# A change to a kernel

A Trainium2 kernel in Tile. Each change is traced through the code before it is run; then its result is given, and at the end why.

## The inputs

From the reference program:

~~~python
D_MODEL = 2048
BATCH = 1
SEQ = 256
DEPTH = 1
D_FF = 5632
FFN_RES_SCALE = 0.5
FOURIER_WIDTH = D_MODEL // 2
FOURIER_GROUPS = 4
FOURIER_GROUP_DIM = FOURIER_WIDTH // FOURIER_GROUPS
LRU_WIDTH = D_MODEL // 2
LRU_HEADS = 8
LRU_HEAD_DIM = LRU_WIDTH // LRU_HEADS
LRU_C = 8.0
N_DIRECTIONS = 2
CONV_WIDTH = 4
CONV_PAD_LEFT = 2
CONV_PAD_RIGHT = CONV_WIDTH - 1 - CONV_PAD_LEFT
N_BRANCHES = 2
IN_WIDTH = FOURIER_WIDTH + 2 * LRU_WIDTH + N_BRANCHES * D_MODEL
RMS_EPS = 1e-6
kernel_name = 'hybrid_fnet_rglru_macaron_encoder'
_drawn_inputs = setup_inputs
def setup_inputs(seed: int = 0) -> dict:
    key = jax.random.key(seed)
    ks = jax.random.split(key, 24)
    L, D, F = DEPTH, D_MODEL, D_FF
    H, Hd = LRU_HEADS, LRU_HEAD_DIM
    def nrm(k, shape, fan_in):
        return jax.random.normal(k, shape, jnp.float32) * (fan_in ** -0.5)
    def gain(k, shape):
        return 1.0 + 0.01 * jax.random.normal(k, shape, jnp.float32)
    def bias(k, shape):
        return 0.01 * jax.random.normal(k, shape, jnp.float32)
    a_c = jax.random.uniform(ks[14], (L, N_DIRECTIONS, H, Hd), jnp.float32, 0.9, 0.999)
    s_lam = a_c ** (1.0 / LRU_C)
    lru_lambda = jnp.log(s_lam) - jnp.log1p(-s_lam)
    return {
        'x': jax.random.normal(ks[0], (BATCH, SEQ, D), jnp.float32),
        'ffn1_norm': gain(ks[1], (L, D)),
        'ffn1_w_gate': nrm(ks[2], (L, D, F), D),
        'ffn1_w_up': nrm(ks[3], (L, D, F), D),
        'ffn1_w_down': nrm(ks[4], (L, F, D), F),
        'mix_norm': gain(ks[5], (L, D)),
        'w_in': nrm(ks[6], (L, D, IN_WIDTH), D),
        'b_gates': bias(ks[7], (L, N_BRANCHES, D)),
        'conv_w': nrm(ks[8], (L, CONV_WIDTH, LRU_WIDTH), CONV_WIDTH),
        'conv_b': bias(ks[9], (L, LRU_WIDTH)),
        'lru_wa': nrm(ks[10], (L, N_DIRECTIONS, H, Hd, Hd), Hd),
        'lru_ba': bias(ks[11], (L, N_DIRECTIONS, H, Hd)),
        'lru_wx': nrm(ks[12], (L, N_DIRECTIONS, H, Hd, Hd), Hd),
        'lru_bx': bias(ks[13], (L, N_DIRECTIONS, H, Hd)),
        'lru_lambda': lru_lambda,
        'proj_a': nrm(ks[15], (L, FOURIER_WIDTH, D), FOURIER_WIDTH),
        'proj_b': nrm(ks[16], (L, LRU_WIDTH, D), LRU_WIDTH),
        'w_out': nrm(ks[17], (L, D, D), D),
        'ffn2_norm': gain(ks[18], (L, D)),
        'ffn2_w_gate': nrm(ks[19], (L, D, F), D),
        'ffn2_w_up': nrm(ks[20], (L, D, F), D),
        'ffn2_w_down': nrm(ks[21], (L, F, D), F),
        'final_norm': gain(ks[22], (D,)),
    }
def setup_inputs(seed=0):
    import zlib
    import numpy as np
    out = dict(_drawn_inputs(seed))
    spreads = {}
    factors = {'ffn1_norm': 8.0,
     'mix_norm': 23.437,
     'b_gates': 46.238,
     'lru_ba': 64.0,
     'lru_bx': 53.038,
     'ffn2_norm': 63.893,
     'final_norm': 32.016,
     'conv_b': 8.0}
    for name, (base, spread) in spreads.items():
        noise = np.random.default_rng([zlib.crc32(name.encode()), seed]).standard_normal(out[name].shape)
        drawn = base * np.exp(spread * noise) if base else spread * noise
        out[name] = __import__('jax').numpy.asarray(drawn.astype(out[name].dtype))
    for name, factor in factors.items():
        out[name] = (out[name] * factor).astype(out[name].dtype)
    return out
~~~

## The kernel

This version passes the check below.

~~~python
from contextlib import ExitStack
import concourse.bass as bass
import concourse.tile as tile
from concourse import mybir
from concourse._compat import with_exitstack
F32 = mybir.dt.float32
F32R = mybir.dt.float32r
AF = mybir.ActivationFunctionType
ALU = mybir.AluOpType
P = 128
T = 256
D = 2048
F = 5632
KD = D // P
KF = F // P
NH = 8
EPS = 1e-6
CH = 16
PC = 8
WARM = 10
X_AFTER = {1: 4, 2: 8, 4: 12}
HT = 130
NB = F // 512
SPLIT = [0] + [3, 4] * 5
GROUPS_DN = [(2, 4)] + [(1, KF)] * (KD // 2 - 2)
def pair_order(s):
    rest, seven = list(range(s, 8)), list(range(s))
    out = [rest.pop(0)]
    while rest or seven:
        if len(rest) > len(seven) + 1 or not seven:
            out.append(rest.pop(0))
        else:
            out.append(seven.pop(0))
            if rest:
                out.append(rest.pop(0))
    return out
C_G1, C_GM, C_G2, C_GF = 0, 16, 32, 48
C_BG = 64
C_CW = 96
C_CB = 128
C_BA = 136
C_BX = 152
C_LAM = 168
NPAR = 184
@with_exitstack
def encoder_kernel(ctx: ExitStack, tc, xT, par, tab, gu1, dn1, win, gates_w, proj, wout, gu2, dn2, eye, outT):
    nc = tc.nc
    ACT, DVE, PE, SP = nc.scalar, nc.vector, nc.tensor, nc.sync
    no_sync = mybir.DependencyInfo(mybir.DependencyClass.NoSync, mybir.DependencyReason.DATA)
    def traced():
        return nc.cur_bb.bb.instructions
    def keep_order(start):
        last = {}
        for i in traced()[start:]:
            if i.engine in last:
                tc.add_manual_dep(i, last[i.engine].name, no_sync, reason="the program's order")
            last[i.engine] = i
    const = ctx.enter_context(tc.tile_pool(name="const", bufs=1))
    wraw = ctx.enter_context(tc.tile_pool(name="wraw", bufs=3))
    unit = ctx.enter_context(tc.tile_pool(name="unit", bufs=35))
    wspl = ctx.enter_context(tc.tile_pool(name="wspl", bufs=8))
    work = ctx.enter_context(tc.tile_pool(name="work", bufs=2))
    psum = ctx.enter_context(tc.tile_pool(name="psum", bufs=4, space=bass.MemoryType.PSUM))
    dram = ctx.enter_context(tc.tile_pool(name="dram", bufs=1, space=bass.MemoryType.DRAM))
    pr = const.tile([P, NPAR], F32, name="pr")
    ones = const.tile([P, P], F32, name="ones")
    DVE.memset(ones, 1.0)
    sp8 = const.tile([P, 16], F32, name="sp8")
    nsp8 = const.tile([P, 16], F32, name="nsp8")
    ACT.copy(sp8, ones[:, 0:16])
    ident = const.tile([P, P], F32, name="ident")
    def unit_tile(dt, shape=(P, 2, 512), name="u"):
        return unit.tile(list(shape), dt, tag="u", name=name)
    class Residual:
        def __init__(self):
            self.new()
        def new(self):
            self.tiles = [unit_tile(F32, (P, 4, T), name="x") for _ in range(KD // 4)]
        def __getitem__(self, key):
            p, k, t = key
            if isinstance(k, int):
                return self.tiles[k // 4][p, k % 4, t]
            assert k.start // 4 == (k.stop - 1) // 4
            return self.tiles[k.start // 4][p, k.start % 4:k.start % 4 + k.stop - k.start, t]
        def put(self, to):
            for i, t in enumerate(self.tiles):
                SP.dma_start(to[:, 4 * i:4 * i + 4, :], t)
        def get(self, src):
            self.new()
            for i, t in enumerate(self.tiles):
                SP.dma_start(t, src[:, 4 * i:4 * i + 4, :])
    x = Residual()
    def new_ps():
        return psum.tile([P, 2, 512], F32, tag="ps", name="ps")
    def col(c):
        return pr[:, c:c + 1]
    warm = new_ps()
    for i in range(WARM):
        PE.matmul(warm[:, 0, 0:P], lhsT=ones, rhs=ones, start=True, stop=True)
    streams = [("gu1", gu1), ("dn1", dn1), ("win", win), ("gates", gates_w), ("proj", proj), ("wout", wout),
               ("gu2", gu2), ("dn2", dn2)]
    chunks, items, first_item = [], [], {}
    for nm, ap in streams:
        first_item[nm] = len(items)
        for c in range(ap.shape[0]):
            if nm in ("gu1", "gu2"):
                blk, n = divmod(c, 8)
                seven = pair_order(SPLIT[blk])[n] < SPLIT[blk]
                items.append((len(chunks), "seven" if seven else "eight" if SPLIT[blk] else "plain"))
            else:
                items += [(len(chunks), h) for h in range(CH // PC)]
            chunks.append(ap[c])
    raws, pieces = {}, {}
    st = {"load": 0, "prep": 0}
    def load_upto(c):
        while st["load"] <= min(c, len(chunks) - 1):
            r = wraw.tile([P, CH * P], F32, tag="raw", name="raw")
            if st["load"] == 0:
                SP.dma_start(pr[:, 0:C_BG], par[:, 0:C_BG])
                SP.dma_start(x[:, 0:2, :], xT[:, 0:2, :])
                SP.dma_start(r[:, 0:4 * P], chunks[0][:, 0:4 * P])
                SP.dma_start(x[:, 2:4, :], xT[:, 2:4, :])
                SP.dma_start(r[:, 4 * P:8 * P], chunks[0][:, 4 * P:8 * P])
                SP.dma_start(r[:, 8 * P:16 * P], chunks[0][:, 8 * P:16 * P])
            elif st["load"] <= 4:
                c = st["load"]
                half = CH * P // 2
                SP.dma_start(r[:, 0:half], chunks[c][:, 0:half])
                SP.dma_start(r[:, half:], chunks[c][:, half:])
                if c in X_AFTER:
                    k = X_AFTER[c]
                    SP.dma_start(x[:, k:k + 4, :], xT[:, k:k + 4, :])
                if c == 4:
                    SP.dma_start(pr[:, C_BG:], par[:, C_BG:])
            else:
                SP.dma_start(r, chunks[st["load"]])
            raws[st["load"]] = r
            st["load"] += 1
    def hi_lo(src, cuts=((0, 2),), pool=None):
        hi, lo = ((pool or wspl).tile([P, 2, 512], F32R, tag="u" if pool else "w", name=n) for n in ("whi", "wlo"))
        for a, b in cuts:
            ACT.copy(hi[:, a:b, :], src[:, a:b, :])
            DVE.tensor_tensor(lo[:, a:b, :], src[:, a:b, :], hi[:, a:b, :].bitcast(F32), ALU.subtract)
        return hi, lo
    def prep_eight(r, first, pool=None):
        out = {}
        for i, names in ((0, ("B12", "B11")), (2, ("B21", "B22"))):
            hi, lo = hi_lo(r[:, i:i + 2, :], ((0, 1), (1, 2)) if first and i == 0 else ((0, 2),), pool)
            for k, n in enumerate(names):
                out[n] = (hi[:, k, :], lo[:, k, :])
        return out
    def prep_seven(r, out):
        b13, b22, t24h, t13h = (unit_tile(F32R, name=n) for n in ("bh", "b22", "t24h", "t13h"))
        t13, t24 = unit_tile(F32, name="t13"), unit_tile(F32, name="t24")
        ACT.copy(b13, r[:, 1:3, :])
        ACT.copy(b22[:, 0, :], r[:, 3, :])
        DVE.tensor_tensor(t13, r[:, 0:4:3, :], r[:, 1::-1, :], ALU.subtract)
        DVE.tensor_tensor(t24[:, 0, :], r[:, 3, :], t13[:, 0, :], ALU.subtract)
        DVE.tensor_tensor(t24[:, 1, :], r[:, 2, :], t24[:, 0, :], ALU.subtract)
        out["B22"] = (b22[:, 0, :], b22[:, 1, :])
        def rest():
            ACT.copy(t24h, t24)
            ACT.copy(t13h, t13)
            DVE.tensor_tensor(b22[:, 1, :], r[:, 3, :], b22[:, 0, :].bitcast(F32), ALU.subtract)
            for names, src, hi in ((("B11", "B21"), r[:, 1:3, :], b13), (("T2", "T4"), t24, t24h), (("T1", "T3"), t13, t13h)):
                lo = unit_tile(F32R, name="lo")
                DVE.tensor_tensor(lo, src, hi.bitcast(F32), ALU.subtract)
                for k, n in enumerate(names):
                    out[n] = (hi[:, k, :], lo[:, k, :])
        return rest
    def prep_upto(q, between=None):
        while st["prep"] <= min(q, len(items) - 1):
            i = st["prep"]
            c, kind = items[i]
            load_upto(c + 2)
            r = raws[c].rearrange("p (s w) -> p s w", s=4)
            if kind == "seven":
                pieces[i] = {}
                rest = prep_seven(r, pieces[i])
                if between is not None:
                    between()
                rest()
            elif kind in ("eight", "plain"):
                pieces[i] = prep_eight(r, i == 0, unit if kind == "plain" and c % 2 else None)
            else:
                hi, lo = hi_lo(r[:, 2 * kind:2 * kind + 2, :])
                pieces[i] = tuple(z.rearrange("p a w -> p (a w)") for z in (hi, lo))
            st["prep"] += 1
            if st["prep"] == len(items) or items[st["prep"]][0] != c:
                del raws[c]
    LOOK = 2
    def run_stream(nm, ops, tile0=0, hooks={}):
        base = first_item[nm] + tile0 // PC
        for q0 in range(0, len(ops), PC):
            q = base + q0 // PC
            prep_upto(q + LOOK)
            hooks.get(q0 // PC, lambda: None)()
            hi, lo = pieces.pop(q)
            group = ops[q0:q0 + PC]
            for t, (o, mv, first, last, done, wide) in enumerate(group):
                w = hi[:, t * P:(t + 1) * P]
                if wide:
                    PE.matmul(o[:, 0:512], lhsT=w, rhs=mv(0, 512), start=first, stop=False)
                else:
                    PE.matmul(o[:, 0:256], lhsT=w, rhs=mv(0, 256), start=first, stop=False)
                    PE.matmul(o[:, 0:256], lhsT=w, rhs=mv(256, 512), start=False, stop=False)
            for t, (o, mv, first, last, done, wide) in enumerate(group):
                PE.matmul(o[:, 0:256], lhsT=lo[:, t * P:(t + 1) * P], rhs=mv(0, 256), start=False, stop=last)
            for op in group:
                if op[4] is not None:
                    op[4]()
    class Pair:
        def __init__(self):
            self.ps = None
        def side(self, i):
            def get():
                if self.ps is None:
                    self.ps = new_ps()
                return self.ps[:, i, :]
            return get
    class Lazy:
        def __init__(self, get):
            self.get, self.v = get, None
        def __getitem__(self, k):
            if self.v is None:
                self.v = self.get()
            return self.v[k]
    def pair_ops(jobs, cut=None, wide=True, each=False):
        n = len(jobs[0][0])
        cut = cut or n
        sides = []
        for m0, m1, done in jobs:
            pair = Pair()
            for i, movs in enumerate((m0, m1)):
                if each:
                    pair = Pair()
                    last = lambda done=done, pair=pair, i=i: done(pair.ps, i)
                else:
                    last = (lambda done=done, pair=pair: done(pair.ps)) if i else None
                sides.append((Lazy(pair.side(i)), movs, last))
        ops = []
        for k0 in range(0, n, cut):
            for o, movs, done in sides:
                for k in range(k0, k0 + cut):
                    ops.append((o, movs[k], k == 0, k == n - 1, done if k == n - 1 else None, wide))
        return ops
    def mov(tile_, i):
        return lambda a, b: tile_[:, i, a:b]
    def gather(ps, scale=None, name="t"):
        s = work.tile([P, 2, T], F32, tag="s", name="s")
        ACT.copy(s, ps[:, :, 256:512])
        t = work.tile([P, 2, T], F32, tag="t", name=name, bufs=3)
        DVE.tensor_tensor(t, ps[:, :, 0:256], s, ALU.add)
        return t
    def times_r(out, t, R):
        DVE.tensor_tensor(out, t, R.unsqueeze(1).to_broadcast([P, 2, T]), ALU.mult)
    def split_to(src, hi, lo):
        ACT.copy(hi, src)
        DVE.tensor_tensor(lo, src, hi.bitcast(F32), ALU.subtract)
    def gain_split(j, cg, mt):
        for i in range(2):
            k = 2 * j + i
            ACT.activation(mt[:, i, 0:256], x[:, k, :], AF.Copy, scale=col(cg + k))
            DVE.scalar_tensor_tensor(mt[:, i, 256:512], x[:, k, :], col(cg + k),
                                     mt[:, i, 0:256].bitcast(F32), ALU.mult, ALU.subtract)
    def sq_acc(j, acc):
        sq = acc if j == 0 else work.tile([P, 2, T], F32, tag="sq", name="sq")
        ACT.activation(sq, x[:, 2 * j:2 * j + 2, :], AF.Square)
        if j:
            DVE.tensor_tensor(acc, acc, sq, ALU.add)
    def rms_scale(acc):
        ps = new_ps()
        for i in range(2):
            PE.matmul(ps[:, 0, 0:256], lhsT=ones, rhs=acc[:, i, :], start=i == 0, stop=i == 1)
        ss = work.tile([P, 2, T], F32, tag="s", name="ss")
        ms, sd = ss[:, 0, :], ss[:, 1, :]
        DVE.tensor_scalar(ms, ps[:, 0, 0:256], 1.0 / D, EPS, ALU.mult, ALU.add)
        ACT.activation(sd, ms, AF.Sqrt)
        ye = work.tile([P, 2, T], F32, tag="t", name="ye", bufs=3)
        y, e = ye[:, 0, :], ye[:, 1, :]
        DVE.reciprocal(y, sd)
        DVE.tensor_tensor(e, ms, y, ALU.mult)
        DVE.tensor_tensor(e, e, y, ALU.mult)
        DVE.tensor_scalar(e, e, -0.5, 1.5, ALU.mult, ALU.add)
        R = work.tile([P, T], F32, tag="R", name="R")
        DVE.tensor_tensor(R, y, e, ALU.mult)
        return R
    def new_acc():
        return work.tile([P, 2, T], F32, tag="acc", name="acc")
    BANKS = ("P3", "P2", "P4", "X", "P1", "P6", "P5", "P7")
    EIGHT = [("P3", "A11", "B12"), ("P3", "A12", "B22"), ("P2", "A11", "B11"), ("P2", "A12", "B21"),
             ("P4", "A21", "B11"), ("P4", "A22", "B21"), ("X", "A21", "B12"), ("X", "A22", "B22")]
    SEVEN = [("P3", "S4", "B22"), ("P2", "A12", "B21"), ("P4", "A22", "T4"), ("P1", "A11", "B11"), ("P6", "S2", "T2"),
             ("P5", "S1", "T1"), ("P7", "S3", "T3")]
    def act_part(norm, p, name):
        i = int(name[1:])
        if name[0] == "S":
            t = norm.sm[p]
            return tuple(t[:, z, P * (i - 1):P * i] for z in range(2))
        row, k = i // 10 - 1, i % 10 - 1
        t = norm.m[p]
        return tuple(t[:, k, 256 * z + P * row:256 * z + P * (row + 1)] for z in range(2))
    def gate_up(nm, norm, hooks, gd, cols_at):
        base = first_item[nm]
        pb = [new_ps() for _ in range(4)]
        bank = {n: pb[i // 2][:, i % 2, :] for i, n in enumerate(BANKS)}
        late, ready, EARLY = [], [], 4
        def combine(b, n):
            g = late[0](n)
            if n == 4:
                late.pop(0)
                ready.append((b, g))
        def block(b):
            R = norm.cols
            a, d, g = (unit_tile(F32, name=n) for n in ("ga", "gd", "gb"))
            if SPLIT[b] == 0:
                def evict(n):
                    ACT.copy((a if n in ("P2", "P4") else d)[:, int(n in ("P4", "X")), :], bank[n])
                def rest(step):
                    if step < 2:
                        ACT.activation(a[:, step, :], a[:, step, :], AF.Silu, scale=norm.cols[:, step:step + 1])
                    if step > 2:
                        i = step - 3
                        DVE.scalar_tensor_tensor(g[:, i, :], d[:, i, :], norm.cols[:, i:i + 1], a[:, i, :], ALU.mult, ALU.mult)
                    return g
                return evict, rest
            c = unit_tile(F32, name="gc")
            xt = work.tile([P, 2 * T], F32, tag="s", name="xt")
            to = {"X": xt, "P3": d[:, 1, :], "P2": a[:, 0, :], "P1": g[:, 0, :], "P4": d[:, 0, :], "P6": a[:, 1, :],
                  "P5": c[:, 1, :], "P7": c[:, 0, :]}
            def evict(n):
                ACT.copy(to[n], bank[n])
            def add_to(o, t):
                nc.gpsimd.dma_start(o, t, accum_op=ALU.add)
            def both(t):
                return t.to_broadcast([P, 2, 512])
            def rest(step):
                if step == 0:
                    DVE.tensor_tensor(a, a, both(g[:, 0:1, :]), ALU.add)
                    DVE.tensor_tensor(xt, xt, c[:, 1, :], ALU.add)
                    DVE.tensor_tensor(c, c, both(a[:, 1:2, :]), ALU.add)
                elif step == 1:
                    add_to(d, c)
                    add_to(xt, c[:, 0, :])
                elif step == 2:
                    ACT.activation(a[:, 0, :], a[:, 0, :], AF.Silu, scale=R[:, 0:1])
                elif step == 3:
                    ACT.activation(d[:, 0, :], d[:, 0, :], AF.Silu, scale=R[:, 1:2])
                    DVE.scalar_tensor_tensor(g[:, 0, :], d[:, 1, :], R[:, 0:1], a[:, 0, :], ALU.mult, ALU.mult)
                else:
                    DVE.scalar_tensor_tensor(g[:, 1, :], xt, R[:, 1:2], d[:, 0, :], ALU.mult, ALU.mult)
                return g
            return evict, rest
        def turn(b, g):
            o = pb[3]
            for j in range(4):
                for h in range(2):
                    PE.transpose(o[:, j // 2, 256 * (j % 2) + P * h:256 * (j % 2) + P * (h + 1)],
                                        g[:, h, P * j:P * (j + 1)], ident)
            gt = unit_tile(F32, name="gt")
            ACT.copy(gt, o)
            ACT.dma_start(gd[b], gt)
        for b in range(NB):
            s = SPLIT[b]
            order = pair_order(s)
            todo = []
            for n, p in enumerate(order):
                prods = SEVEN if p < s else EIGHT
                if b == 0 and n == 0:
                    prods = sorted(prods, key=lambda z: z[1] in ("A12", "A22"))
                todo.append([(o, p, x, y) for o, x, y in prods])
            flat = [z[0] for w in todo for z in w]
            left = {o: flat.count(o) for o in set(flat)}
            begun, gone, out = set(), set(), []
            for n, w in enumerate(todo):
                q = base + 8 * b + n
                prep_upto(q + 1)
                hooks.get(8 * b + n, lambda: None)()
                if 8 * b + n == cols_at:
                    norm.columns(pb[2])
                parts = pieces.pop(q)
                for i, (o, p, x, y) in enumerate(w):
                    if b > 1 and n == 1 and i == 3:
                        turn(*ready.pop(0))
                    (xh, xl), (yh, yl) = act_part(norm, p, x), parts[y]
                    left[o] -= 1
                    for k, (lhs, rhs) in enumerate(((xh, yh), (xh, yl), (xl, yh))):
                        PE.matmul(bank[o], lhsT=lhs, rhs=rhs, start=o not in begun, stop=left[o] == 0 and k == 2)
                        begun.add(o)
                full = [o for i in range(0, 8, 2) for o in BANKS[i:i + 2] if o in left and left[o] == 0 and o not in gone
                        and all(left.get(z, 0) == 0 for z in BANKS[i:i + 2])]
                gone.update(full)
                if full and not out:
                    out.extend(block(b))
                    late.append(out[1])
                def empty(k):
                    for o in full[:k]:
                        out[0](o)
                    del full[:k]
                prep_upto(q + LOOK, lambda: empty(EARLY))
                empty(8)
                if b and n < 5:
                    combine(b - 1, n)
        return lambda n: combine(NB - 1, n), lambda: turn(*ready.pop(0))
    def ffn(gu_nm, dn_nm, norm, after, cols_at, hooks={}, last=None, dn_hooks={}):
        start = len(traced())
        gd = [dram.tile([P, 2, 512], F32, name=f"{dn_nm}_{b}") for b in range(NB)]
        G, raw_g = [], []
        def load_g(b):
            if b < NB:
                t = unit_tile(F32, name="gf")
                SP.dma_start(t, gd[b])
                raw_g.append(t)
        def split_g(b):
            if b < NB:
                for i in range(2):
                    G.append(unit_tile(F32R, name="G"))
                    split_to(raw_g[b][:, i, :].rearrange("p (a t) -> p a t", a=2), G[-1][:, :, 0:256], G[-1][:, :, 256:512])
        hooks = dict(hooks) | {8 * NB - 4: lambda: load_g(0), 8 * NB - 3: lambda: load_g(1), 8 * NB - 1: lambda: split_g(0)}
        combine, turn = gate_up(gu_nm, norm, hooks, gd, cols_at)
        def ahead(t):
            def run():
                if t < 5:
                    combine(t)
                if t in (1, 5):
                    turn()
                load_g(t + 2)
                split_g(t + 1)
            return run
        dn_hooks = dict(dn_hooks) | {2 * t: ahead(t) for t in range(NB)}
        movs = [(lambda a, b, k=k: G[k // 2][:, k % 2, a:b]) for k in range(KF)]
        jobs = []
        for j in range(KD // 2):
            def done(ps, j=j):
                residual(ps, j, 0.5)
                after(j)
            jobs.append((movs, movs, done))
        def last_done(ps, i):
            k = KD - 2 + i
            DVE.scalar_tensor_tensor(x[:, k, :], ps[:, i, 0:256], 0.5, x[:, k, :], ALU.mult, ALU.add)
            last(i)
        ops, j = [], 0
        for n, cut in GROUPS_DN:
            if last and j == KD // 2 - 1:
                ops += pair_ops([(movs, movs, last_done)], wide=False, each=True)
            else:
                ops += pair_ops(jobs[j:j + n], cut)
            j += n
        run_stream(dn_nm, ops, 0, dn_hooks)
        keep_order(start)
    def residual(ps, j, scale):
        xs = x[:, 2 * j:2 * j + 2, :]
        s = work.tile([P, 2, T], F32, tag="s", name="s")
        ACT.activation(s, ps[:, :, 256:512], AF.Copy, scale=scale)
        DVE.tensor_tensor(s, s, xs, ALU.add)
        DVE.scalar_tensor_tensor(xs, ps[:, :, 0:256], scale, s, ALU.mult, ALU.add)
    def root_columns(tot, y):
        ms, e = (work.tile([P, 2], F32, tag=n, name=n, bufs=1) for n in ("sm1", "sm3"))
        DVE.tensor_scalar(ms, tot[:, 0:2, 0], 1.0 / D, EPS, ALU.mult, ALU.add)
        ACT.activation(y, ms, AF.Sqrt)
        DVE.reciprocal(y, y)
        DVE.tensor_tensor(e, y, y, ALU.mult)
        DVE.scalar_tensor_tensor(e, e, -0.5, ms, ALU.mult, ALU.mult)
        DVE.scalar_tensor_tensor(y, e, 1.5, y, ALU.add, ALU.mult)
    class Norm:
        def __init__(self, cg):
            self.cg, self.m, self.R, self.acc, self.sm, self.cols = cg, [], None, None, {}, None
        def moving(self, j):
            mt = unit_tile(F32R, name="m")
            gain_split(j, self.cg, mt)
            self.m.append(mt)
        def square(self, j):
            if j == 0:
                self.acc = new_acc()
            sq_acc(j, self.acc)
        def sums(self, p):
            xg = work.tile([P, 2, T], F32, tag="t", name="xg", bufs=3)
            for i in range(2):
                ACT.activation(xg[:, i, :], x[:, 2 * p + i, :], AF.Copy, scale=col(self.cg + 2 * p + i))
            sf = work.tile([P, 4, P], F32, tag="s", name="sf")
            a11, a21, a12, a22 = (xg[:, k, P * h:P * (h + 1)] for k in range(2) for h in range(2))
            DVE.tensor_tensor(sf[:, 0, :], a21, a22, ALU.add)
            DVE.tensor_tensor(sf[:, 2, :], a11, a21, ALU.subtract)
            DVE.tensor_tensor(sf[:, 1, :], sf[:, 0, :], a11, ALU.subtract)
            DVE.tensor_tensor(sf[:, 3, :], a12, sf[:, 1, :], ALU.subtract)
            t = unit_tile(F32R, name="sm")
            split_to(sf.rearrange("p a t -> p (a t)"), t[:, 0, :], t[:, 1, :])
            self.sm[p] = t
        def columns(self, tot):
            for h in range(2):
                for i in range(2):
                    PE.matmul(tot[:, h, 0:1], lhsT=self.acc[:, i, h * P:(h + 1) * P], rhs=ones[:, 0:1],
                                     start=i == 0, stop=i == 1)
            self.cols = const.tile([P, 2], F32, name=f"cols{self.cg}")
            root_columns(tot, self.cols)
        def tile_ready(self, j):
            self.moving(j)
            self.square(j)
        def scale(self):
            if self.R is None:
                self.R = rms_scale(self.acc)
            return self.R
    def tables():
        tbc, tbt = unit_tile(F32, name="tbc"), unit_tile(F32, name="tbt")
        ACT.dma_start(tbc[:, :, 0:256], tab[:, :, 0:256])
        ACT.dma_start(tbt[:, :, 0:2 * HT], tab[:, :, 256:256 + 2 * HT])
        tch, tcos, tsin = (unit_tile(F32R, name=n) for n in ("tch", "tcos", "tsin"))
        split_to(tbc[:, :, 0:256], tch[:, :, 0:256], tch[:, :, 256:512])
        split_to(tbt[:, :, 0:HT], tcos[:, :, 0:HT], tcos[:, :, HT:2 * HT])
        split_to(tbt[:, :, HT:2 * HT], tsin[:, :, 0:HT], tsin[:, :, HT:2 * HT])
        return tch, tcos, tsin
    def decay():
        lam = pr[:, C_LAM:C_LAM + 16]
        ab = work.tile([P, 16], F32, tag="sm1", name="ab", bufs=1)
        ACT.activation(ab, lam, AF.Abs)
        ex = work.tile([P, 16], F32, tag="sm2", name="ex", bufs=1)
        ACT.activation(ex, ab, AF.Exp, scale=-1.0)
        dn = work.tile([P, 16], F32, tag="sm3", name="dn", bufs=1)
        DVE.tensor_scalar(dn, ex, 2.0, None, ALU.add)
        DVE.reciprocal(dn, dn)
        z = work.tile([P, 16], F32, tag="sm4", name="z", bufs=1)
        DVE.tensor_tensor(z, ex, dn, ALU.mult)
        z2 = work.tile([P, 16], F32, tag="sm5", name="z2", bufs=1)
        DVE.tensor_tensor(z2, z, z, ALU.mult)
        acc = work.tile([P, 16], F32, tag="sm6", name="pacc", bufs=1)
        DVE.memset(acc, 2.0 / 19)
        for n in range(17, 0, -2):
            DVE.tensor_tensor(acc, acc, z2, ALU.mult)
            DVE.tensor_scalar(acc, acc, 2.0 / n, None, ALU.add)
        DVE.tensor_tensor(acc, acc, z, ALU.mult)
        mx = work.tile([P, 16], F32, tag="sm7", name="mx", bufs=1)
        DVE.tensor_scalar(mx, lam, -1.0, 0.0, ALU.mult, ALU.max)
        DVE.tensor_tensor(mx, mx, acc, ALU.add)
        DVE.tensor_scalar(sp8, mx, 8.0, None, ALU.mult)
        DVE.tensor_scalar(nsp8, mx, -8.0, None, ALU.mult)
    def mix(nm, after):
        m, R_get = nm.m, nm.scale
        movs = [mov(m[k // 2], k % 2) for k in range(KD)]
        zhl, v, vhl, gl, gates, yhl = [], [], [], [], [], []
        def win_pairs(n, done):
            ops = []
            for j in range(n):
                ops += pair_ops([(movs, movs, lambda ps, j=j: done(j, ps))], KD // 2)
            return ops
        def rec_done(j, ps):
            R = R_get()
            t = gather(ps)
            zp = work.tile([P, 2, 260], F32, tag="zp", name="zp", bufs=1)
            DVE.memset(zp[:, :, 0:2], 0.0)
            DVE.memset(zp[:, :, 258:260], 0.0)
            times_r(zp[:, :, 2:258], t, R)
            if j % 2 == 0:
                v.append(unit_tile(F32, (P, 4, T), name="v"))
            vt = v[j // 2]
            vh = unit_tile(F32R, name="vh")
            for i in range(2):
                h = 2 * j + i
                o = vt[:, 2 * (j % 2) + i, :]
                w = [col(C_CW + 4 * h + k) for k in range(4)]
                ACT.activation(o, zp[:, i, 0:256], AF.Identity, scale=w[0], bias=col(C_CB + h))
                for k in range(1, 4):
                    DVE.scalar_tensor_tensor(o, zp[:, i, k:k + 256], w[k], o, ALU.mult, ALU.add)
            vs = vt[:, 2 * (j % 2):2 * (j % 2) + 2, :]
            split_to(vs, vh[:, :, 0:256], vh[:, :, 256:512])
            vhl.append(vh)
        def four_done(j, ps):
            t = gather(ps)
            times_r(t, t, R_get())
            zt = unit_tile(F32R, name="zt")
            split_to(t, zt[:, :, 0:256], zt[:, :, 256:512])
            zhl.append(zt)
        def gelu_done(j, ps):
            t = gather(ps)
            times_r(t, t, R_get())
            if j % 2 == 0:
                gl.append(unit_tile(F32, (P, 4, T), name="gl"))
            ACT.activation(gl[j // 2][:, 2 * (j % 2):2 * (j % 2) + 2, :], t, AF.Gelu_apprx_tanh)
        def gate_done(d, ps):
            t = gather(ps)
            times_r(t, t, R_get())
            if d % 2 == 0:
                gates.append(unit_tile(F32, (P, 4, T), name="gt"))
            for b in range(2):
                ACT.activation(gates[d // 2][:, 2 * (d % 2) + b, :], t[:, b, :], AF.Sigmoid, bias=col(C_BG + 16 * b + d))
        ahl = []
        def dft_channels(g):
            zt = zhl[g]
            ps = new_ps()
            for b in range(2):
                n = 0
                for k in range(2):
                    for z, t in ((0, 0), (0, 1), (1, 0)):
                        PE.matmul(ps[:, b, 0:256], lhsT=zt[:, k, 256 * z + b * P:256 * z + (b + 1) * P],
                                         rhs=tch[:, k, 256 * t:256 * (t + 1)], start=n == 0, stop=n == 5)
                        n += 1
            ab = unit_tile(F32R, name="ab")
            split_to(ps[:, :, 0:256], ab[:, :, 0:256], ab[:, :, 256:512])
            ahl.append((ab, ps))
        def dft_tokens(g):
            ab, ps = ahl[g]
            po = new_ps()
            for i, tabl in ((0, tcos), (1, tsin)):
                for k in range(2):
                    PE.matmul(po[:, i, 0:2 * HT], lhsT=ab[:, k, i * P:(i + 1) * P], rhs=tabl[:, k, 0:2 * HT],
                                     start=k == 0, stop=False)
                    PE.matmul(po[:, i, 0:HT], lhsT=ab[:, k, 256 + i * P:256 + (i + 1) * P], rhs=tabl[:, k, 0:HT],
                                     start=False, stop=k == 1)
            p128 = ps[0:1, 0, 256:256 + HT]
            n = 0
            for k in range(2):
                for z, t in ((0, 0), (0, 1), (1, 0)):
                    c0 = 256 * z + P
                    PE.matmul(p128, lhsT=ab[:, k, c0:c0 + 1], rhs=tcos[:, k, t * HT:(t + 1) * HT],
                                     start=n == 0, stop=n == 5)
                    n += 1
            s = work.tile([P, 2, T], F32, tag="s", name="s")
            pq = work.tile([P, 2, T], F32, tag="t", name="pq", bufs=3)
            y = work.tile([P, 2, T], F32, tag="t", name="y", bufs=3)
            ACT.copy(s[:, :, 0:HT], po[:, :, HT:2 * HT])
            DVE.tensor_tensor(pq[:, :, 0:HT], po[:, :, 0:HT], s[:, :, 0:HT], ALU.add)
            DVE.memset(pq[0:1, 1, 0:HT], 0.0)
            DVE.tensor_tensor(y[:, 0, 0:129], pq[:, 0, 0:129], pq[:, 1, 0:129], ALU.subtract)
            DVE.tensor_tensor(y[:, 1, 0:129], pq[:, 0, 0:129], pq[:, 1, 0:129], ALU.add)
            ACT.copy(y[0:1, 1, 0:129], p128[:, 0:129])
            ACT.copy(y[:, :, 129:256], y[:, ::-1, 127:0:-1])
            ACT.copy(y[0:1, :, 129:256], y[0:1, :, 127:0:-1])
            yt = unit_tile(F32R, name="ya")
            split_to(y, yt[:, :, 0:256], yt[:, :, 256:512])
            yhl.append(yt)
        def gelu_dft_done(j, ps):
            gelu_done(j, ps)
            if j < 3:
                dft_channels(j + 1)
            dft_tokens(j)
        ri, us, yb = {}, {}, []
        def lru_gate_done(h, which, ps):
            if (which, h // 2) not in ri:
                ri[which, h // 2] = unit_tile(F32, (P, 2, 2, T), name="ri")
            o = ri[which, h // 2]
            for d in range(2):
                ACT.activation(o[:, h % 2, d, :], ps[:, d, 0:256], AF.Sigmoid, bias=col((C_BA, C_BX)[which] + 2 * h + d))
        def lru_tanh(h):
            if h % 2 == 0:
                us[h // 2] = unit_tile(F32, (P, 2, 2, T), name="uu")
            for d in range(2):
                ACT.activation(us[h // 2][:, h % 2, d, :], ri[0, h // 2][:, h % 2, d, :], AF.Tanh,
                               scale=sp8[:, 2 * h + d:2 * h + d + 1])
        def lru_exp(h):
            for d in range(2):
                r = ri[0, h // 2][:, h % 2, d, :]
                ACT.activation(r, r, AF.Exp, scale=nsp8[:, 2 * h + d:2 * h + d + 1])
        def lru_root(p):
            a, u, ig = (z.rearrange("p a b t -> p (a b t)") for z in (ri[0, p], us[p], ri[1, p]))
            q = unit_tile(F32, (P, 4 * T), name="q")
            DVE.tensor_tensor(q, a, a, ALU.mult)
            DVE.scalar_tensor_tensor(u, q, 1.0, u, ALU.add, ALU.mult)
            ACT.activation(u, u, AF.Sqrt)
            DVE.tensor_tensor(u, u, ig, ALU.mult)
        def lru_scan(h):
            a, u = ri[0, h // 2][:, h % 2, :, :], us[h // 2][:, h % 2, :, :]
            vv = v[h // 4][:, h % 4, :]
            DVE.tensor_tensor(u, u, vv.unsqueeze(1).to_broadcast([P, 2, T]), ALU.mult)
            DVE.tensor_tensor_scan(u[:, 0, :], a[:, 0, :], u[:, 0, :], 0.0, ALU.mult, ALU.add)
            DVE.tensor_tensor_scan(u[:, 1, ::-1], a[:, 1, ::-1], u[:, 1, ::-1], 0.0, ALU.mult, ALU.add)
        def lru_out(p):
            u = us[p]
            y = work.tile([P, 2, T], F32, tag="t", name="yr", bufs=3)
            DVE.tensor_tensor(y, u[:, :, 0, :], u[:, :, 1, :], ALU.add)
            DVE.tensor_tensor(y, y, gl[p // 2][:, 2 * (p % 2):2 * (p % 2) + 2, :], ALU.mult)
            yt = unit_tile(F32R, name="yb")
            split_to(y, yt[:, :, 0:256], yt[:, :, 256:512])
            yb.append(yt)
        lru_hooks = {}
        for c in range(2):
            q = 144 * (c + 1) // PC + 1
            for n, f in enumerate([(lru_tanh, h) for h in range(4 * c, 4 * c + 4)] +
                                  [(lru_exp, h) for h in range(4 * c, 4 * c + 4)] +
                                  [(lru_root, p) for p in range(2 * c, 2 * c + 2)] +
                                  [(g, z) for p in range(2 * c, 2 * c + 2)
                                   for g, z in ((lru_scan, 2 * p), (lru_scan, 2 * p + 1), (lru_out, p))]):
                lru_hooks[q + n] = lambda f=f: f[0](f[1])
        run_stream("win", win_pairs(4, four_done), 0)
        tch, tcos, tsin = tables()
        run_stream("win", win_pairs(4, rec_done), 128)
        dft_channels(0)
        run_stream("win", win_pairs(4, gelu_dft_done), 256)
        ops = []
        for d in range(KD):
            ops += pair_ops([(movs, movs, lambda ps, d=d: gate_done(d, ps))], KD // 2)
            if d < NH:
                mv = [mov(vhl[d // 2], d % 2)]
                for which in range(2):
                    ops += pair_ops([(mv, mv, lambda ps, h=d, which=which: lru_gate_done(h, which, ps))], wide=False)
        run_stream("gates", ops, 0, lru_hooks)
        mg = []
        ops = []
        for d in range(KD):
            def done(ps, d=d):
                t = gather(ps)
                DVE.tensor_tensor(t, t, gates[d // 2][:, 2 * (d % 2):2 * (d % 2) + 2, :], ALU.mult)
                g = work.tile([P, T], F32, tag="g", name="mgd")
                DVE.tensor_tensor(g, t[:, 0, :], t[:, 1, :], ALU.add)
                if d % 2 == 0:
                    mg.append(unit_tile(F32R, name="mg"))
                split_to(g, mg[d // 2][:, d % 2, 0:256], mg[d // 2][:, d % 2, 256:512])
            ops += pair_ops([([mov(yhl[k // 2], k % 2) for k in range(8)], [mov(yb[k // 2], k % 2) for k in range(8)], done)])
        run_stream("proj", ops)
        ops = []
        for j in range(KD // 2):
            def done(ps, j=j):
                residual(ps, j, 1.0)
                after(j)
            mvs = [mov(mg[k // 2], k % 2) for k in range(KD)]
            ops += pair_ops([(mvs, mvs, done)], KD // 2)
        run_stream("wout", ops)
    n1 = Norm(C_G1)
    load_upto(2)
    for j in range(2):
        n1.moving(j)
        prep_upto(j)
    def each(f, js):
        return lambda: [f(j) for j in js]
    hooks = {0: each(n1.moving, [2, 3]), 1: each(n1.moving, [4, 5]), 2: each(n1.moving, [6]), 3: each(n1.moving, [7]),
             4: each(n1.square, range(3)), 5: each(n1.square, range(3, 6)), 6: each(n1.square, range(6, 8)),
             7: lambda: ACT.dma_start(ident, eye), 8: each(n1.sums, [3])}
    hooks |= {k: (lambda k=k, h=h: (h(), n1.sums(k - 3))) for k, h in list(hooks.items()) if 3 <= k <= 5}
    nm = Norm(C_GM)
    ffn("gu1", "dn1", n1, nm.tile_ready, 8, hooks, dn_hooks={14: lambda: x.get(xT), 30: decay})
    n2 = Norm(C_G2)
    mix(nm, n2.tile_ready)
    acc = new_acc()
    sums = []
    def gain(k):
        ACT.activation(x[:, k, :], x[:, k, :], AF.Copy, scale=col(C_GF + k))
    def final_pair(j):
        if j == KD // 2 - 1:
            return
        sq_acc(j, acc)
        if j == 0:
            ACT.activation(nsp8[:, 0:1], acc[:, 0, 0:1], AF.Sqrt)
        gain(2 * j)
        gain(2 * j + 1)
    def add_sums(t, start, stop):
        for h in range(2):
            PE.matmul(sums[0][:, h, 0:1], lhsT=t[:, h * P:(h + 1) * P], rhs=ones[:, 0:1], start=start, stop=stop)
    def final_last(i):
        k = KD - 2 + i
        sq = work.tile([P, 2, T], F32, tag="sq", name="sq")
        if i == 0:
            sums.append(new_ps())
            ACT.activation(sq[:, 0, :], x[:, k, :], AF.Square)
            DVE.tensor_tensor(acc[:, 0, :], acc[:, 0, :], sq[:, 0, :], ALU.add)
        else:
            DVE.tensor_tensor(sq[:, 0, :], x[:, k, :], x[:, k, :], ALU.mult)
            add_sums(sq[:, 0, :], False, True)
        gain(k)
    def sums_so_far():
        add_sums(acc[:, 0, :], True, False)
        add_sums(acc[:, 1, :], False, False)
    xd = dram.tile([P, KD, T], F32, name="xd")
    ffn("gu2", "dn2", n2, final_pair, 2, {2 + p: (lambda p=p: n2.sums(p)) for p in range(4)} | {6: lambda: x.put(xd)},
        last=final_last, dn_hooks={14: lambda: x.get(xd), 86: sums_so_far})
    tot = sums[0]
    y = work.tile([P, 2], F32, tag="sm2", name="sm2", bufs=1)
    root_columns(tot, y)
    Rp = new_ps()[:, 0, 0:256]
    dg = work.tile([P, T], F32, tag="R", name="dg")
    for h in range(2):
        DVE.tensor_scalar(dg[:, h * P:(h + 1) * P], ident, y[:, h:h + 1], None, ALU.mult)
        PE.matmul(Rp[:, h * P:(h + 1) * P], lhsT=ones, rhs=dg[:, h * P:(h + 1) * P], start=True, stop=True)
    for j in range(KD // 2):
        xs = x[:, 2 * j:2 * j + 2, :]
        DVE.tensor_tensor(xs, xs, Rp.unsqueeze(1).to_broadcast([P, 2, T]), ALU.mult)
        SP.dma_start(outT[:, 2 * j:2 * j + 2, :], xs)
def kernel(**inputs):
    import numpy as np
    import concourse.bacc as bacc
    from concourse.bass_utils import run_bass_kernel_spmd
    a = {k: np.asarray(v) for k, v in inputs.items()}
    def tiles(w):
        k, n = w.shape
        return w.reshape(k // P, P, n // P, P).transpose(2, 0, 1, 3)
    def chunked(t):
        t = t.reshape(-1, P, P)
        return np.ascontiguousarray(t.reshape(-1, CH, P, P).transpose(0, 2, 1, 3).reshape(-1, P, CH * P))
    def per_part(v):
        return v.reshape(-1, P).T
    def pairs(t):
        t = t.reshape(-1, 2, 2, KD // 2, P, P)
        return t.transpose(0, 2, 1, 3, 4, 5).reshape(-1, P, P)
    def gate_up(n):
        g, u = (a[f"{n}_w_{z}"][0].reshape(8, 2, P, NB, 512) for z in ("gate", "up"))
        out = np.empty((NB, 8, P, 4, 512), np.float32)
        for b in range(NB):
            for i, p in enumerate(pair_order(SPLIT[b])):
                for k, (z, h) in enumerate(((u, 0), (g, 0), (g, 1), (u, 1))):
                    out[b, i, :, k] = z[p, h, :, b]
        return out.reshape(NB * 8, P, CH * P)
    def down(n):
        t = tiles(a[f"{n}_w_down"][0])
        out, d = [], 0
        for c, cut in GROUPS_DN:
            g = t[2 * d:2 * (d + c)].reshape(2 * c, KF // cut, cut, P, P)
            out.append(g.transpose(1, 0, 2, 3, 4).reshape(-1, P, P))
            d += c
        return chunked(np.concatenate(out))
    w = a["w_in"][0]
    order = np.concatenate([256 * g + np.concatenate([np.arange(P + 1), np.arange(255, P, -1)]) for g in range(4)])
    four, rec, gelu, gts = (tiles(z) for z in (w[:, :1024][:, order], w[:, 1024:2048], w[:, 2048:3072], w[:, 3072:]))
    win = chunked(np.concatenate([pairs(four), pairs(rec), pairs(gelu)], axis=0))
    gts = pairs(np.stack([gts[:16], gts[16:]], axis=1)).reshape(16, 32, P, P)
    wa = a["lru_wa"][0].transpose(1, 0, 2, 3)
    wx = a["lru_wx"][0].transpose(1, 0, 2, 3)
    lru = np.concatenate([wa, wx], axis=1)
    gates = chunked(np.concatenate([np.concatenate([gts[:NH], lru], axis=1).reshape(-1, P, P),
                                    gts[NH:].reshape(-1, P, P)], axis=0))
    proj = chunked(np.stack([tiles(a["proj_a"][0][order]), tiles(a["proj_b"][0])], axis=1))
    cw = a["conv_w"][0].reshape(4, NH, P).transpose(2, 1, 0).reshape(P, 32)
    def heads(v):
        return v[0].reshape(2, NH, P).transpose(2, 1, 0).reshape(P, 16)
    par = np.concatenate([
        per_part(a["ffn1_norm"][0]), per_part(a["mix_norm"][0]), per_part(a["ffn2_norm"][0]), per_part(a["final_norm"]),
        per_part(a["b_gates"][0]), cw, per_part(a["conv_b"][0]),
        heads(a["lru_ba"]), heads(a["lru_bx"]), heads(a["lru_lambda"]),
    ], axis=1)
    cs = np.arange(256)
    kept = cs[:P + 1]
    rows = np.concatenate([cs[:P], cs[P:P + 1], cs[:P:-1]])
    def angle(i, j):
        return 2.0 * np.pi * ((i[:, None] * j[None, :]) % 256) / 256.0
    tab = np.concatenate([np.cos(angle(rows, kept)), np.sin(angle(rows, kept[1:P])),
                          np.cos(angle(cs, cs[:HT])), np.sin(angle(cs, cs[:HT]))], axis=1) / 16.0
    tab = tab.astype(np.float32).reshape(2, P, 256 + 2 * HT).transpose(1, 0, 2)
    xT = a["x"][0].T.reshape(KD, P, T).transpose(1, 0, 2)
    arrays = {
        "xT": xT, "par": par, "tab": tab,
        "gu1": gate_up("ffn1"), "dn1": down("ffn1"),
        "win": win, "gates_w": gates, "proj": proj, "wout": chunked(pairs(tiles(a["w_out"][0]))),
        "gu2": gate_up("ffn2"), "dn2": down("ffn2"),
    }
    arrays["eye"] = np.eye(P, dtype=np.float32)
    arrays = {k: np.ascontiguousarray(v) for k, v in arrays.items()}
    nc = bacc.Bacc("TRN2", target_bir_lowering=False, num_devices=1, dynamic_dma_scratch_size=1024)
    args = [nc.dram_tensor(k, v.shape, mybir.dt.from_np(v.dtype), kind="ExternalInput").ap() for k, v in arrays.items()]
    out = nc.dram_tensor("outT", (P, KD, T), F32, kind="ExternalOutput").ap()
    with tile.TileContext(nc) as tc:
        encoder_kernel(tc, *args, out)
    r = run_bass_kernel_spmd(nc, [arrays], core_ids=[0])
    got = r.results[0]["outT"]
    return np.ascontiguousarray(got.transpose(2, 1, 0).reshape(1, T, D))
~~~

## The check

Each version is built for the chip and then run in the instruction-level simulator with its race detector on. The run must end, and the outputs must be finite and agree with the reference within bounds. A version can fail by a data race, a semaphore race, a deadlock, NaN or inf, wrong values, a read of memory that it has not written, or a refusal by the build. The simulator fills memory that was never written with NaN and refuses most reads of bytes that still belong to an earlier tile. Tile gives a tile its slot at its first write; tiles of one tag take their slots in the order in which the code first writes them, while other ready work may be reordered; a deadlock over slots is found when the kernel is built.

## Change 1, to the kernel above

~~~diff
--- before.py
+++ after.py
@@ -22,7 +22,7 @@
 HT = 130
 NB = F // 512
 SPLIT = [0] + [3, 4] * 5
-GROUPS_DN = [(2, 4)] + [(1, KF)] * (KD // 2 - 2)
+GROUPS_DN = [(3, 4)] + [(1, KF)] * (KD // 2 - 3)
 def pair_order(s):
     rest, seven = list(range(s, 8)), list(range(s))
     out = [rest.pop(0)]
@@ -67,7 +67,6 @@
     DVE.memset(ones, 1.0)
     sp8 = const.tile([P, 16], F32, name="sp8")
     nsp8 = const.tile([P, 16], F32, name="nsp8")
-    ACT.copy(sp8, ones[:, 0:16])
     ident = const.tile([P, P], F32, name="ident")
     def unit_tile(dt, shape=(P, 2, 512), name="u"):
         return unit.tile(list(shape), dt, tag="u", name=name)
@@ -116,10 +115,11 @@
         while st["load"] <= min(c, len(chunks) - 1):
             r = wraw.tile([P, CH * P], F32, tag="raw", name="raw")
             if st["load"] == 0:
-                SP.dma_start(pr[:, 0:C_BG], par[:, 0:C_BG])
-                SP.dma_start(x[:, 0:2, :], xT[:, 0:2, :])
+                ACT.dma_start(x[:, 0:2, :], xT[:, 0:2, :])
                 SP.dma_start(r[:, 0:4 * P], chunks[0][:, 0:4 * P])
-                SP.dma_start(x[:, 2:4, :], xT[:, 2:4, :])
+                ACT.dma_start(pr[:, 0:C_BG], par[:, 0:C_BG])
+                ACT.dma_start(x[:, 2:4, :], xT[:, 2:4, :])
+                ACT.copy(sp8, ones[:, 0:16])
                 SP.dma_start(r[:, 4 * P:8 * P], chunks[0][:, 4 * P:8 * P])
                 SP.dma_start(r[:, 8 * P:16 * P], chunks[0][:, 8 * P:16 * P])
             elif st["load"] <= 4:
@@ -189,11 +189,14 @@
             if st["prep"] == len(items) or items[st["prep"]][0] != c:
                 del raws[c]
     LOOK = 2
-    def run_stream(nm, ops, tile0=0, hooks={}):
+    def run_stream(nm, ops, tile0=0, hooks={}, later=False):
         base = first_item[nm] + tile0 // PC
+        waiting = []
         for q0 in range(0, len(ops), PC):
             q = base + q0 // PC
             prep_upto(q + LOOK)
+            if waiting and q0 // PC % 2:
+                waiting.pop(0)()
             hooks.get(q0 // PC, lambda: None)()
             hi, lo = pieces.pop(q)
             group = ops[q0:q0 + PC]
@@ -207,7 +210,9 @@
             for t, (o, mv, first, last, done, wide) in enumerate(group):
                 PE.matmul(o[:, 0:256], lhsT=lo[:, t * P:(t + 1) * P], rhs=mv(0, 256), start=False, stop=last)
             for op in group:
-                if op[4] is not None:
+                if op[4] is not None and later and q0 + PC < len(ops):
+                    waiting.append(op[4])
+                elif op[4] is not None:
                     op[4]()
     class Pair:
         def __init__(self):
@@ -402,8 +407,8 @@
                 if b and n < 5:
                     combine(b - 1, n)
         return lambda n: combine(NB - 1, n), lambda: turn(*ready.pop(0))
-    def ffn(gu_nm, dn_nm, norm, after, cols_at, hooks={}, last=None, dn_hooks={}):
-        start = len(traced())
+    def ffn(gu_nm, dn_nm, norm, after, cols_at, hooks={}, last=None, dn_hooks={}, start=None):
+        start = len(traced()) if start is None else start
         gd = [dram.tile([P, 2, 512], F32, name=f"{dn_nm}_{b}") for b in range(NB)]
         G, raw_g = [], []
         def load_g(b):
@@ -427,7 +432,7 @@
                 load_g(t + 2)
                 split_g(t + 1)
             return run
-        dn_hooks = dict(dn_hooks) | {2 * t: ahead(t) for t in range(NB)}
+        dn_hooks = dict(dn_hooks) | {3 * t: ahead(t) for t in range(NB)}
         movs = [(lambda a, b, k=k: G[k // 2][:, k % 2, a:b]) for k in range(KF)]
         jobs = []
         for j in range(KD // 2):
@@ -446,7 +451,7 @@
             else:
                 ops += pair_ops(jobs[j:j + n], cut)
             j += n
-        run_stream(dn_nm, ops, 0, dn_hooks)
+        run_stream(dn_nm, ops, 0, dn_hooks, True)
         keep_order(start)
     def residual(ps, j, scale):
         xs = x[:, 2 * j:2 * j + 2, :]
@@ -713,6 +718,7 @@
             mvs = [mov(mg[k // 2], k % 2) for k in range(KD)]
             ops += pair_ops([(mvs, mvs, done)], KD // 2)
         run_stream("wout", ops)
+    start = len(traced())
     n1 = Norm(C_G1)
     load_upto(2)
     for j in range(2):
@@ -725,7 +731,7 @@
              7: lambda: ACT.dma_start(ident, eye), 8: each(n1.sums, [3])}
     hooks |= {k: (lambda k=k, h=h: (h(), n1.sums(k - 3))) for k, h in list(hooks.items()) if 3 <= k <= 5}
     nm = Norm(C_GM)
-    ffn("gu1", "dn1", n1, nm.tile_ready, 8, hooks, dn_hooks={14: lambda: x.get(xT), 30: decay})
+    ffn("gu1", "dn1", n1, nm.tile_ready, 8, hooks, dn_hooks={14: lambda: x.get(xT), 46: decay}, start=start)
     n2 = Norm(C_G2)
     mix(nm, n2.tile_ready)
     acc = new_acc()
~~~

### Trace

1. The hunks in order.
   - `GROUPS_DN` goes from one group of 2 jobs to one of 3 (cut 4), then 5 single jobs.
   - The `ACT.copy(sp8, ...)` at the top goes, and reappears inside `load_upto` at load 0.
   - At load 0, `pr` and `x[:, 0:4]` move from the SP queue to the ACT queue.
   - `run_stream` gains `later` and a `waiting` list that defers `done` callbacks (psum tag "ps", x, work "s").
   - `ffn` gains `start`. The `ahead` hooks move from `2 * t` to `3 * t`. The down stream runs with `later=True`.
   - `start` is taken before `n1`. `decay` moves from hook 30 to 46.

2. Job count and host layout. 3 + 5 = 8 jobs = KD // 2. In `pair_ops`, the first group has 11 cuts × 6 sides × 4 = 264 ops, which is 33 groups of 8. Each single job has 88 ops, 11 groups. The total is 33 + 55 = 88 groups, or 704 tiles = 44 chunks of 16. On the host, `down` reshapes `t[0:6]` to (6, 11, 4, P, P) and transposes to (cut, side, k), the same nesting as `for k0 ... for o ... for k`. The 264 tiles are not a whole number of chunks (16.5), but `chunked(np.concatenate(out))` cuts after concatenation, and 264 / 8 = 33 keeps item borders. The weights match.

3. Is each G tile present when used? Groups 3i to 3i+2 read k = 4i..4i+3, so G[2i] and G[2i+1], appended by `split_g(i)`. That runs in `ahead(i-1)` at hook 3(i-1), and `split_g(0)` runs at gate-up hook 87. First trip: group 0 needs G[0], G[1], present. Middle: group 15 needs G[10], G[11], split at hook 12. Last: group 30 needs G[20], G[21], split at hook 27. Its raw tile `raw_g[10]` comes from `load_g(10)` at t = 8, hook 24. The final turns are block 9 at t = 1 (hook 3) and block 10 at t = 5 (hook 15), after `combine(4)` at hook 12 put block 10 in `ready`. `load_g(9)` is at hook 21. Every gd tile is written before its read in program order.

4. Hook collisions. `dict(dn_hooks) | {...}` lets the right side win. Before, the keys were 0, 2, ..., 20, so 14 was overridden and `x.get` never ran: the old x tiles stayed live. Now the keys are 0, 3, ..., 30, so 14 survives and `x.get` runs for the first time. This is a real behaviour change. 46 and 86 are not in the set, so `decay` and `sums_so_far` survive; leaving `decay` at 30 would have lost it.

5. Does `x.get` bring the right values? In ffn1 x is only read before the down stream (`moving`, `square`, `sums`), so it still equals xT. In ffn2, x holds the sum after `mix`, and `x.put(xd)` at gate-up hook 6 writes all four tiles. The `n2.sums` reads are at hooks 2 to 5, and nothing writes x between put and get. The get reads the DRAM tile `xd`. The Trainium skill's DMA page says that a shared queue does not order a DMA reading what another wrote, so a semaphore wait is needed. `xd` is a pool tile with tracked accesses, like `gd`, so Tile emits that wait. The first residual is popped at group 31, after the get.

6. Unit slots (35, first writes in code order). During gate-up the old x tiles are now released, so four fewer are held than before. At hook 14, live tiles are 12 G from splits 0..5, `gf` for block 6, the remaining `g` of block 10 and 4 new x: about 18. Late in ffn1's down stream, as job 7 starts, they are 22 G + 4 x + 7 `m` = 33. All `gf`, `gt` and block tiles have had their last use by then. 33 fits in 35, and each release precedes in program order.

7. PSUM slots (4 tiles of two banks). Three jobs open at groups 0, 1, 2 while `pb[3]` is still needed by `turn` at hooks 3 and 15. That makes 3 + 1 = 4, exactly the pool. `pb[0]`, `pb[1]` and `pb[2]` were emptied by `empty(8)` in the last gate-up item. Is another tile requested before hook 15? `combine` touches no PSUM tile, and no `done` has run, so no.

8. Deferred `done`s. Job 0 ends in group 30 (ops 240..247), popped at 31. Job 1 ends in 31, popped at 33. Job 2 ends in 32, popped at 35. Job 3's first write is in group 33: `pb[3]` was freed by the copy at hook 15, and job 0's tile was freed at 31. Job 3 ends in 43, popped 45, while job 4 opens at 44: two live. Jobs 4, 5, 6 end in 54, 65, 76 and pop at 55, 67, 77. Callbacks stay in order j = 0, 1, 2, ..., so `self.m` and `acc` (created at j == 0) are right.

9. Is any callback left in `waiting` at the end? In ffn1, job 7 ends in group 87, where `q0 + PC < len(ops)` is false, so it runs directly with the list empty. In ffn2 job 7 uses `each`: side 0's op 43 lies in group 82, popped at 83; side 1 runs directly at 87. `sums.append` happens at 83 and `sums_so_far` at 86 reads `sums[0]`, so the name exists. The addition of the k = 14 square to `acc[:, 0, :]` also precedes 86. `final_last(1)` closes with stop. Late-bound `pair` is safe: `pair=pair` is a default.

10. Load hunk. `pr[:, 0:C_BG]` and `x[:, 2:4]` are issued before `n1.moving(0)`, and Tile waits per access. A plain ACT DMA is allowed. `sp8` and `ones` are both defined earlier, with `ones` set by the DVE memset. The first use of `sp8` as data is `lru_tanh`, after `decay` at 46 rewrote it. `nsp8` is unaffected.

11. Wider `keep_order`. Could fixing prelude order create a cycle? r3's load in `prep_upto(1)` needs raw slot 0, whose readers are in `prep_upto(0)`, traced earlier. `x[:, 12:16]` is loaded with chunk 4, before hook 2's `moving(6)`, since `prep_upto(q + 1)` there reaches item 3 and load 5. All producers and releases precede their waiters in program order, so edges along that order close no cycle. In ffn2, `start is None` gives the old behaviour.

12. `decay` at 46 uses work tags sm1 to sm7. The earlier users of sm1 and sm3 are `root_columns` at gate-up item 8, long finished. `pr[:, C_BG:]` is loaded at chunk 4. It precedes `mix`.

13. Weighing: no fault was found. The riskiest new access is the now live `x.get(xd)` and the slots it takes, closed by `6: lambda: x.put(xd)` and the count of 33 of 35. Next is the PSUM pool at exactly four, closed by `turn` at hook 15 before group 33. The forecast is a pass, with slot allocation the remaining risk.

Verdict before the run: it passes the check (chance of passing: 88 in 100).

### Result

The version passed the check. It also gave the right result on a Trainium2 chip.

## Why change 1 passed

A near version read memory that it had not written, or went out of bounds:

~~~text
RuntimeError: Attempt to read data for sbuf tensor nsp8_79 (id: 9) accessed memory that's uninitialized
~~~

From that version to this one:

~~~diff
--- before.py
+++ after.py
@@ -22,5 +22,5 @@
 HT = 130
 NB = F // 512
-SPLIT = [0] + [4, 3, 4, 4, 3] * 2
+SPLIT = [0] + [3, 4] * 5
 GROUPS_DN = [(3, 4)] + [(1, KF)] * (KD // 2 - 3)
 def pair_order(s):
@@ -68,5 +68,4 @@
     sp8 = const.tile([P, 16], F32, name="sp8")
     nsp8 = const.tile([P, 16], F32, name="nsp8")
-    ACT.copy(sp8, ones[:, 0:16])
     ident = const.tile([P, P], F32, name="ident")
     def unit_tile(dt, shape=(P, 2, 512), name="u"):
@@ -117,8 +116,9 @@
             r = wraw.tile([P, CH * P], F32, tag="raw", name="raw")
             if st["load"] == 0:
-                SP.dma_start(pr[:, 0:C_BG], par[:, 0:C_BG])
-                SP.dma_start(x[:, 0:2, :], xT[:, 0:2, :])
+                ACT.dma_start(x[:, 0:2, :], xT[:, 0:2, :])
                 SP.dma_start(r[:, 0:4 * P], chunks[0][:, 0:4 * P])
-                SP.dma_start(x[:, 2:4, :], xT[:, 2:4, :])
+                ACT.dma_start(pr[:, 0:C_BG], par[:, 0:C_BG])
+                ACT.dma_start(x[:, 2:4, :], xT[:, 2:4, :])
+                ACT.copy(sp8, ones[:, 0:16])
                 SP.dma_start(r[:, 4 * P:8 * P], chunks[0][:, 4 * P:8 * P])
                 SP.dma_start(r[:, 8 * P:16 * P], chunks[0][:, 8 * P:16 * P])
@@ -732,5 +732,5 @@
     hooks |= {k: (lambda k=k, h=h: (h(), n1.sums(k - 3))) for k, h in list(hooks.items()) if 3 <= k <= 5}
     nm = Norm(C_GM)
-    ffn("gu1", "dn1", n1, nm.tile_ready, 8, hooks, dn_hooks={14: lambda: x.get(xT), 30: decay}, start=start)
+    ffn("gu1", "dn1", n1, nm.tile_ready, 8, hooks, dn_hooks={14: lambda: x.get(xT), 46: decay}, start=start)
     n2 = Norm(C_G2)
     mix(nm, n2.tile_ready)
~~~

Python's dict union decides it: in `dict(dn_hooks) | {3 * t: ahead(t) for t in range(NB)}` the right side wins on equal keys. With NB = 11 its keys are 0, 3, ..., 30. Moving `ahead` from `2 * t` to `3 * t` therefore claims key 30, which the passing kernel (keys 0 to 20) left free for `decay`. The change moves `decay` to 46, no multiple of 3 and above 30, so it runs.

The near version keeps `30: decay`; `ahead(10)` replaces it and `decay` is never traced. `decay` is the only writer of `nsp8` ahead of `lru_exp`, which takes it as `scale`; the later one-column write in `final_pair` comes after mix. The message names `nsp8_79` as uninitialized. It does not name the reader; `lru_exp` is likely. `sp8` raises nothing because `ACT.copy(sp8, ones[:, 0:16])` fills it with ones, so `lru_tanh` would silently use a wrong scale.

The same rule frees key 14, formerly 2 × 7, so `x.get` now runs. It reads xT, or `xd` filled by `x.put(xd)` at gate-up hook 6, and comes before the first residual at group 31.

The deferred callbacks hold too: jobs 0, 1 and 2 pop at groups 31, 33 and 35, and job 3 opens at 33 with `pb[3]` free since hook 15.

The trace in hindsight. The forecast was right. Step 4 decided it: keys 0 to 30 in threes, 14 freed, 46 and 86 kept, and "leaving `decay` at 30 would have lost it", exactly what the near version's run shows. Recounted: 33 + 55 = 88 groups, 44 chunks, pops at 31, 33, 35, 45, 55, 67, 77 and 83, and 22 + 4 + 7 = 33 unit tiles. The run settles the doubts over slots in steps 6 and 7 and over a build cycle in step 11; the correct chip result agrees with step 5's order between the write and the read of `xd`.

To carry over. When the stride of a generated hook table changes, list its keys and compare them with every hook merged beneath it, both those newly overwritten and those newly released, then find what each one alone writes.
